# A change to a kernel

A Trainium2 kernel in Tile. Each change is traced through the code before it is run; then its result is given, and at the end why.

## The inputs

From the reference program:

~~~python
D_MODEL = 1024
BATCH = 1
SEQ = 256
DEPTH = 2
CTX_LEN = 256
GRID_W = 64
N_HEADS = 8
Q_LORA = 384
KV_LORA = 256
QK_NOPE = 64
QK_ROPE = 32
V_DIM = 64
QK_DIM = QK_NOPE + QK_ROPE
ROPE_BASE = 10000.0
Q_BLOCK = 128
F_GROUPS = 4
F_GROUP_W = 128
F_WIDTH = F_GROUPS * F_GROUP_W
RNN_WIDTH = 512
RNN_HEADS = 8
RNN_BLOCK = RNN_WIDTH // RNN_HEADS
RNN_CONV = 4
LRU_C = 8.0
D_FF = 2816
FFN_CONV = 3
N_BRANCH = 3
N_MOD = 6
EPS = 1e-6
IN_SIZES = (Q_LORA, KV_LORA, QK_ROPE, F_WIDTH, RNN_WIDTH, RNN_WIDTH, N_BRANCH * D_MODEL)
D_IN = Q_LORA + KV_LORA + QK_ROPE + F_WIDTH + 2 * RNN_WIDTH + N_BRANCH * D_MODEL
kernel_name = 'hybrid_mla_fnet_rglru_prefix_dit'
_drawn_inputs = setup_inputs
def setup_inputs(seed: int = 0) -> dict:
    key = jax.random.key(seed)
    ks = jax.random.split(key, 40)
    f32 = jnp.float32
    L, D = DEPTH, D_MODEL
    def nrm(k, shape, scale):
        return jax.random.normal(k, shape, f32) * scale
    def gain(k, shape):
        return 1.0 + 0.02 * jax.random.normal(k, shape, f32)
    u = jax.random.uniform(ks[20], (L, 2, RNN_WIDTH), f32, 0.9, 0.999)
    s = u ** (1.0 / LRU_C)
    rg_lambda = jnp.log(s) - jnp.log1p(-s)
    return {
        'x': nrm(ks[0], (BATCH, SEQ, D), 1.0),
        'c': nrm(ks[1], (BATCH, D), 1.0),
        'ctx': nrm(ks[2], (BATCH, CTX_LEN, D), 1.0),
        'c_ctx': nrm(ks[3], (D,), 1.0),
        'w_ada': nrm(ks[4], (L, D, N_MOD * D), 0.02),
        'b_ada': nrm(ks[5], (L, N_MOD * D), 0.02),
        'norm_mix': gain(ks[6], (L, D)),
        'norm_ffn': gain(ks[7], (L, D)),
        'w_in': nrm(ks[8], (L, D, D_IN), D ** -0.5),
        'q_norm': gain(ks[9], (L, Q_LORA)),
        'kv_norm': gain(ks[10], (L, KV_LORA)),
        'w_uq': nrm(ks[11], (L, Q_LORA, N_HEADS, QK_DIM), Q_LORA ** -0.5),
        'w_ukv': nrm(ks[12], (L, KV_LORA, N_HEADS, QK_NOPE + V_DIM), KV_LORA ** -0.5),
        'w_o_attn': nrm(ks[13], (L, N_HEADS * V_DIM, D), (N_HEADS * V_DIM) ** -0.5),
        'w_o_fourier': nrm(ks[14], (L, F_WIDTH, D), F_WIDTH ** -0.5),
        'rnn_conv_w': nrm(ks[15], (L, RNN_CONV, RNN_WIDTH), RNN_CONV ** -0.5),
        'rnn_conv_b': nrm(ks[16], (L, RNN_WIDTH), 0.02),
        'rg_w_a': nrm(ks[17], (L, 2, RNN_HEADS, RNN_BLOCK, RNN_BLOCK), RNN_BLOCK ** -0.5),
        'rg_b_a': nrm(ks[18], (L, 2, RNN_WIDTH), 0.02),
        'rg_w_x': nrm(ks[19], (L, 2, RNN_HEADS, RNN_BLOCK, RNN_BLOCK), RNN_BLOCK ** -0.5),
        'rg_b_x': nrm(ks[21], (L, 2, RNN_WIDTH), 0.02),
        'rg_lambda': rg_lambda,
        'w_o_rnn': nrm(ks[22], (L, RNN_WIDTH, D), RNN_WIDTH ** -0.5),
        'w_out': nrm(ks[23], (L, D, D), D ** -0.5),
        'w_up': nrm(ks[24], (L, D, 2 * D_FF), D ** -0.5),
        'ffn_conv_w': nrm(ks[25], (L, FFN_CONV, 2 * D_FF), FFN_CONV ** -0.5),
        'ffn_conv_b': nrm(ks[26], (L, 2 * D_FF), 0.02),
        'w_down': nrm(ks[27], (L, D_FF, D), D_FF ** -0.5),
        'final_norm': gain(ks[28], (D,)),
    }
def setup_inputs(seed=0):
    import zlib
    import numpy as np
    out = dict(_drawn_inputs(seed))
    spreads = {}
    factors = {'norm_mix': 3.616,
     'norm_ffn': 5.232,
     'q_norm': 8.0,
     'kv_norm': 8.0,
     'rg_b_a': 8.0,
     'rg_b_x': 8.0,
     'ffn_conv_b': 5.361,
     'final_norm': 2.696}
    for name, (base, spread) in spreads.items():
        noise = np.random.default_rng([zlib.crc32(name.encode()), seed]).standard_normal(out[name].shape)
        drawn = base * np.exp(spread * noise) if base else spread * noise
        out[name] = __import__('jax').numpy.asarray(drawn.astype(out[name].dtype))
    for name, factor in factors.items():
        out[name] = (out[name] * factor).astype(out[name].dtype)
    return out
~~~

## The kernel

This version passes the check below. Parts that the changes do not touch are left out, as marked.

~~~python
import math
from contextlib import ExitStack, contextmanager
import numpy as np
import concourse.bass as bass
import concourse.tile as tile
from concourse import mybir
from concourse.masks import make_identity
from concourse._compat import with_exitstack
F32 = mybir.dt.float32
F32R = mybir.dt.float32r
AF = mybir.ActivationFunctionType
ALU = mybir.AluOpType
AX = mybir.AxisListType
P = 128
RATE = 0.5
ATT = dict(sc=2, pt=1, mm=3, pv=1)
AHEAD = 1
D = 1024
SEQ = 256
CTX = 256
T = CTX + SEQ
DEPTH = 2
HEADS = 8
QL = 384
KVL = 256
NOPE = 64
ROPE = 32
VD = 64
GRID_W = 64
FG = 4
FW = 512
RNN = 512
DFF = 2816
NF = DFF // P
EPS = 1e-6
SCALE = (NOPE + ROPE) ** -0.5
C_CQ, C_CKV, C_KR, C_UF, C_UR, C_UG, C_GL = 0, 384, 640, 672, 1184, 1696, 2208
def constants():
    inv = (10000.0 ** (-np.arange(8, dtype=np.float32) / np.float32(8))).astype(np.float32)
    pos = np.arange(SEQ)
    row = (pos // GRID_W).astype(np.float32)
    col = (pos % GRID_W).astype(np.float32)
    ang = np.concatenate([row[:, None] * inv, col[:, None] * inv], axis=-1).astype(np.float32)
    c, s = np.cos(ang.astype(np.float64)).T, np.sin(ang.astype(np.float64)).T
    rot = np.zeros((64, T))
    rot[:32, :CTX] = 1.0
    rot[:32, CTX:] = np.concatenate([c, c])
    rot[32:, CTX:] = np.concatenate([-s, s])
    one = np.ones((64, T))
    rope = np.stack([np.concatenate([one, rot]), np.concatenate([rot, one])]).astype(np.float32)
    n = np.arange(SEQ)
    a = 2 * np.pi * ((n[:, None] * n[None, :]) % SEQ) / SEQ
    dft_l = np.concatenate([np.cos(a), np.sin(a)], axis=1) / math.sqrt(SEQ)
    n = np.arange(P)
    a = 2 * np.pi * ((n[:, None] * n[None, :]) % P) / P
    dft_c = np.concatenate([np.cos(a), -np.sin(a)], axis=1) / math.sqrt(P)
    sel = (np.arange(64)[:, None] % 32 == np.arange(P)[None, :] % 32).astype(np.float32)
    return {"rope": rope, "dft_l": dft_l.astype(np.float32), "dft_c": dft_c.astype(np.float32), "sel": sel}
@with_exitstack
def backbone(ctx: ExitStack, tc: tile.TileContext, a: dict, out: bass.AP):
    nc = tc.nc
    const = ctx.enter_context(tc.tile_pool(name="const", bufs=1))
    par = ctx.enter_context(tc.tile_pool(name="par", bufs=2))
    small = ctx.enter_context(tc.tile_pool(name="small", bufs=4))
    wp = ctx.enter_context(tc.tile_pool(name="wp", bufs=3))
    count = [0]
    def nm(s):
        count[0] += 1
        return f"{s}_{count[0]}"
    where = {}
    def slot(s, tag="n", dtype=F32R, w=512):
        pool, bufs = where[tag]
        return pool.tile([P, w], dtype, tag=tag, name=nm(s), bufs=bufs)
    def pair(s, tag, w=512):
        return slot(s + "h", tag, w=w), slot(s + "l", tag, w=w)
    @contextmanager
    def phase(name, **tags):
        with tc.tile_pool(name=nm(name), bufs=1, reuse_waits="tile") as pool:
            was = {t: where.get(t) for t in tags}
            where.update({t: (pool, n) for t, n in tags.items()})
            yield
            where.update(was)
    bank_of = {}
    @contextmanager
    def banks(alias={}, **tags):
        with tc.tile_pool(name=nm("banks"), bufs=1, space=bass.MemoryType.PSUM, reuse_waits="tile") as pool:
            was = dict(bank_of)
            bank_of.update({t: (pool, t, n) for t, n in tags.items()})
            bank_of.update({t: (pool, u, tags[u]) for t, u in alias.items()})
            yield
            bank_of.clear()
            bank_of.update(was)
    def bank(s, tag=None):
        pool, t, n = bank_of[tag or s]
        return pool.tile([P, 512], F32, tag=t, name=nm(s), bufs=n)
    def mm(o, lhsT, rhs, start, stop):
        nc.tensor.matmul(o, lhsT, rhs, start=start, stop=stop)
    def gemm(o, parts):
        n = len(parts)
        for i, (wh, wl, xh, xl) in enumerate(parts):
            mm(o, wh, xh, i == 0, False)
            mm(o, wh, xl, False, False)
            mm(o, wl, xh, False, i == n - 1)
    def copy(eng, out, in_):
        if eng is nc.scalar:
            nc.scalar.copy(out, in_)
        else:
            eng.tensor_copy(out, in_)
    def split(hi, lo, src, lo_eng=None, hi_eng=None):
        copy(hi_eng or nc.scalar, hi, src)
        (lo_eng or nc.vector).tensor_tensor(lo, src, hi, op=ALU.subtract)
    def chunk(src, kt, c, tag="raw"):
        t = slot("raw", tag, F32, 2048)
        v = t[:, : kt * c].rearrange("p (k c) -> p k c", c=c)
        tc.keep_in_program_order(nc.sync.dma_start(v, src))
        return v
    def chain(*gens):
        for g in gens:
            yield from g
    ticks = []
    def load(src, kt, c):
        if ticks:
            ticks[0]()
        return chunk(src.rearrange("(k p) c -> p k c", p=P), kt, c)
    wmode = {"hi": [nc.scalar], "lo": [nc.vector], "n": 0}
    def wunit(kt, c):
        return [
            wp.tile([P, 1024], F32R, tag=t, name=nm(t))[:, : kt * c].rearrange("p (k c) -> p k c", c=c) for t in ("wh", "wl")
        ]
    def wsplit(h, lo, v):
        n = wmode["n"]
        split(h, lo, v, wmode["lo"][n % len(wmode["lo"])], wmode["hi"][n % len(wmode["hi"])])
    def unit(v):
        h, lo = wunit(v.shape[1], v.shape[2])
        wsplit(h, lo, v)
        wmode["n"] += 1
        return h, lo
    def columns(w, c0, c1):
        kt = w.shape[0] // P
        for c in range(c0, c1, 256):
            n = min(256, c1 - c)
            v = load(w[:, c : c + n], kt, n)
            for j in range(0, n, P):
                yield unit(v[:, :, j : j + P])
    def run(main, side=None, every=1):
        while True:
            left = side is not None and next(side, True) is None
            for _ in range(every):
                if next(main, True) is not None and not left:
                    return
    def zip_steps(*gens):
        for g in gens:
            yield from g
    ctx.enter_context(phase("all", h=16, n=3, s=2, acc=1, raw=3))
    ctx.enter_context(banks(e=1))
    ident = const.tile([P, P], F32, tag="ident", name="ident")
    make_identity(nc, ident)
    ones = const.tile([P, P], F32, tag="ones", name="ones")
    nc.gpsimd.memset(ones, 1.0)
    eps = const.tile([P, 1], F32, tag="eps", name="eps")
# ... lines 161 to 166 left out
    cvec = const.tile([P, 8, 32], F32, tag="cvec", name="cvec")
    nc.gpsimd.memset(cvec, 0.0)
    nc.scalar.activation(cvec[:, :, 0:2], pc[:, 0:16].rearrange("p (s k) -> p k s", s=2), AF.Silu)
    xr = [const.tile([P, T], F32, tag=f"xr{j}", name=f"xr{j}") for j in range(8)]
    def load_tokens():
        toks = [chunk(a[n][0].rearrange("(k p) c -> p k c", p=P), 2, D, "first") for n in ("ctx", "x")]
        for j in range(8):
            pt = bank("pt", "lat")
            for tt in range(4):
                nc.tensor.transpose(pt[:, tt * P : (tt + 1) * P], toks[tt // 2][:, tt % 2, j * P : (j + 1) * P], ident)
            copy((nc.vector, nc.scalar)[j % 2], xr[j], pt)
    def load_tables():
        for e in range(2):
            nc.gpsimd.dma_start(rope[e], a["rope"][e])
        nc.gpsimd.dma_start(s32[0], a["sel"])
    rope = [const.tile([P, T], F32, tag=f"rope{e}", name=f"rope{e}") for e in range(2)]
    s32 = []
    sel = const.tile([64, P], F32R, tag="sel", name="sel")
    def params(l, eng, tag="raw", w=2048):
# ... lines 186 to 204 left out
        def fetch(i):
            r = 0
            for name, src, k in packs[i]:
                eng.dma_start(rows4[r : r + k, i, :], src)
                r += k
        def spread_out(i):
            n = sum(g[2] for g in packs[i])
            pp = bank("pp", "e")
            tc.keep_in_program_order(nc.tensor.transpose(pp[:, 0:n], rows4[0:n, i, :], ident[0:n, 0:n]))
            cols = par.tile([P, n], F32, tag=f"cols{i}", name=nm("cols"))
            nc.vector.tensor_copy(cols, pp[:, 0:n])
            r = 0
            for name, src, k in packs[i]:
                col[name] = cols[:, r : r + k]
                r += k
# ... lines 220 to 230 left out
        sm = lambda s: small.tile([P, 8], F32, tag="sp", name=nm(s), bufs=8)
# ... lines 232 to 253 left out
        cpos = par.tile([P, 8], F32, tag="cpos", name=nm("cpos"))
        nc.vector.tensor_scalar(cpos, sp, 8.0, None, op0=ALU.mult)
        cneg = par.tile([P, 8], F32, tag="cneg", name=nm("cneg"))
        nc.vector.tensor_scalar(cneg, sp, -8.0, None, op0=ALU.mult)
        col["cpos"], col["cneg"] = cpos, cneg
        yield
    def ada_steps(l, blk, col, res, tag="raw"):
        pa = bank("pa", "e")
        for k in range(8):
# ... lines 263 to 278 left out
        yield
    def ada_half(l, blk, hf, col, res, tag):
        pa = bank("pa", "lat")[:, 0:256]
        w = a["w_ada"][l][:, blk * 2048 : (blk + 1) * 2048].rearrange("(i q p) (c f) -> p i q c f", p=P, q=2, c=2)
# ... lines 283 to 301 left out
    def spread(steps, rate):
        n = [0.0]
        def tick():
            n[0] += rate
            while n[0] >= 1.0:
                n[0] -= 1.0
                next(steps, None)
        ticks[:] = [tick]
    def emit(steps, n=1 << 30):
        for _ in range(n):
            if next(steps, True):
                return
    def gains(scale, g, fs=(slice(0, 8),), t=None):
        if t is None:
            t = par.tile([P, 2, 8], F32, tag="gain", name=nm("gain"), bufs=2)
        for f in fs:
            gb = g[:, f].unsqueeze(1).to_broadcast([P, 2, f.stop - f.start])
            nc.vector.scalar_tensor_tensor(t[:, :, f], scale[:, :, f], 1.0, gb, op0=ALU.add, op1=ALU.mult)
        return t
    class SumSquares:
        def __init__(self, count, n, apart=1):
            self.summed, self.n, self.terms = count - apart, n, []
        def add(self, i, t, eng=nc.gpsimd, r=None):
            r = r or slice(0, self.n)
            apart = i - self.summed + 1
            if i == 0 or apart <= 0 or len(self.terms) == apart:
                sq = slot("sq", "s" if i else "acc", F32)
                if i == 0 or apart > 0:
                    self.terms.append(sq)
            else:
                sq = self.terms[apart]
            nc.scalar.activation(sq[:, r], t[:, r], AF.Square)
            if i > 0 and apart <= 0:
                eng.tensor_tensor(self.terms[0][:, r], self.terms[0][:, r], sq[:, r], op=ALU.add)
        def inv_rms(self, width, r=None):
# ... lines 337 to 343 left out
            r = small.tile([P, 4], F32, tag="r", name=nm("r"))[:, 0:ntt]
# ... lines 345 to 348 left out
        def inv_rms_rows(self, width, r=None):
            r = self.inv_rms(width, r)
            ntt = r.shape[1]
            rb = bank("rb")[:, 0 : ntt * P]
            for i in range(ntt):
                mm(rb[:, i * P : (i + 1) * P], r[:, i : i + 1].to_broadcast([P, P]), ident, True, True)
            return rb
    def modulate(j, h, r, rb, gain, shift):
        s, f = r.start // CTX, slot("hf", "n", F32)
        g, b = gain[:, s, j : j + 1], shift[:, s, j : j + 1]
        nc.vector.scalar_tensor_tensor(f[:, r], xr[j][:, r], g, rb, op0=ALU.mult, op1=ALU.mult)
        nc.scalar.activation(h[0][:, r], f[:, r], AF.Identity, bias=b)
        nc.vector.scalar_tensor_tensor(h[1][:, r], f[:, r], b, h[0][:, r], op0=ALU.add, op1=ALU.subtract)
    def streams(t0):
        return [slice(s * CTX, (s + 1) * CTX) for s in range(t0 // CTX, 2)]
    def modulated(hs, squares, t0, scale, col, shift, norm="norm_ffn"):
        rbs = []
        def emit_stream(r):
            rbs.append((r, squares.inv_rms_rows(D, slice(r.start - t0, r.stop - t0))))
            if r.stop == T:
                gain = gains(scale, col[norm])
                hs.extend(pair("h", "h") for _ in range(8))
                for r, rb in rbs:
                    for j, h in enumerate(hs):
                        modulate(j, h, r, rb, gain, shift)
        return emit_stream
    def normed(tiles, g, width, n, tag):
        sq = SumSquares(len(tiles), n)
        for i, t in enumerate(tiles):
            sq.add(i, t[:, 0:n], nc.vector)
        rb = sq.inv_rms_rows(width)
        res = []
        for i, t in enumerate(tiles):
            f = slot("nf", "n", F32)
            nc.vector.scalar_tensor_tensor(f[:, 0:n], t[:, 0:n], g[:, i : i + 1], rb, op0=ALU.mult, op1=ALU.mult)
            hi, lo = pair("n", tag, n)
            split(hi, lo, f[:, 0:n])
            res.append((hi, lo))
        return res
    def project(u, xs, r, parts=None, tag="mm"):
        hv, lv = u
        o = bank("proj", tag)[:, 0 : r.stop - r.start]
        for q in parts or [r]:
            oq = o[:, q.start - r.start : q.stop - r.start]
            gemm(oq, [(hv[:, k, :], lv[:, k, :], xs[k][0][:, q], xs[k][1][:, q]) for k in range(len(xs))])
        return o
    ALL = slice(0, T)
    def mixer(l, col, ada_cols, last, h, tiles_of, steps, squares, first, then, open_banks):
        t0 = CTX if last else 0
        W = T - t0
        NS = W // CTX
        X, Y = slice(t0, T), slice(0, W)
        w_in = a["w_in"][l]
        def latents():
            v2 = slot("raw", "raw", F32, 2048)[:, 0:1280].rearrange("p (k c) -> p k c", c=160)
            vs = []
            for half in range(2):
                r = slice(half * 512, (half + 1) * 512)
                vs.append(load(w_in[r, 0:512], 4, 512))
                nc.sync.dma_start(
                    v2[:, 4 * half : 4 * half + 4, :], w_in[r, 512:672].rearrange("(k p) c -> p k c", p=P)
                )
                yield
            parts = ((0, 0, P, ALL), (1, P, P, ALL), (0, P, 64, ALL), (2, 0, P, X), (2, P, P, X), (1, 0, P, X))
            os, us = [], []
            def units(half):
                uh, ul = wunit(4, 192)
                v = v2[:, 4 * half : 4 * half + 4, :]
                for d0, c0, w in ((0, 0, 160), (160, 144, 16), (176, 128, 16)):
                    wsplit(uh[:, :, d0 : d0 + w], ul[:, :, d0 : d0 + w], v[:, :, c0 : c0 + w])
                us[:] = [(uh, ul), unit(vs[half][:, :, 256:512]), unit(vs[half][:, :, 0:256])]
            def partial(half, i):
                ui, c0, m, r = parts[i]
                c = slice(c0, c0 + m)
                qs = streams(0) if l > 0 and half == 0 and r.start == 0 else [r]
                for q in qs:
                    o = os[i][:, q.start - r.start : q.stop - r.start]
                    for k in range(4):
                        (hh, hl), first, end = h[4 * half + k], half == 0 and k == 0 and q is qs[0], half == 1 and k == 3
                        mm(o, us[ui][0][:, k, c], hh[:, q], first, False)
                        mm(o, us[ui][0][:, k, c], hl[:, q], False, False)
                        mm(o, us[ui][1][:, k, c], hh[:, q], False, end)
            def evacuated(i, tag):
                t = slot("lr", tag, F32, parts[i][3].stop - parts[i][3].start)
                copy(nc.scalar, t, os[i])
                return t
            units(0)
            yield
            os[:] = [bank("lat")[0 : p[2], 0 : p[3].stop - p[3].start] for p in parts]
            tiles_of(0)
            yield
            tiles_of(1)
            for i in range(6):
                partial(0, i)
            yield
            units(1)
            for i in range(3):
                partial(1, i)
            ckv = [evacuated(1, "pt"), evacuated(0, "pt")]
            ckvn = normed(ckv, col["kv_norm"], KVL, T, "ckvn")
            for i in range(3, 6):
                partial(1, i)
            kf = slot("kf", "n", F32)
            nc.vector.tensor_tensor(kf[0:64, :], os[2], rope[1][0:64, :], op=ALU.mult)
            krh, krl = pair("kr", "pr")
            split(krh[0:64, :], krl[0:64, :], kf[0:64, :])
            o = bank("krot", "rb")
            mm(o, sel, krh[0:64, :], True, False)
            mm(o, sel, krl[0:64, :], False, True)
            keys = []
            for i in range(nkeys):
                two = []
                for e in range(2):
                    hi, lo = pair("k", "key")
                    r = slice(64, 128) if e == 0 else slice(0, 64)
                    split(hi[r, :], lo[r, :], o[r, :])
                    two.append((hi, lo))
                keys.append(two)
            cq = [evacuated(i, "att") for i in (3, 4, 5)]
            lats.extend((cq, ckvn, keys))
            yield
        def fourier():
            U = []
            for half in range(2):
                v = load(w_in[:, C_UF + half * 256 : C_UF + (half + 1) * 256], 8, 256)
                us = [unit(v[:, 0:4, :]), unit(v[:, 4:8, :])]
                f = slice(half * 256, (half + 1) * 256)
                for i in range(W // P):
                    r = slice(t0 + i * P, t0 + (i + 1) * P)
                    o = bank("uf", "mg")[:, 0:256]
                    gemm(
                        o,
                        [
                            (h[k][0][:, r], h[k][1][:, r], us[k // 4][0][:, k % 4, :], us[k // 4][1][:, k % 4, :])
                            for k in range(8)
                        ],
                    )
                    if half == 0:
                        U.append(pair("U", "U" if last else "M"))
                    split(U[i][0][:, f], U[i][1][:, f], o)
            v = load(a["dft_l"], 2, 512)
            dl = []
            for k in range(2):
                dl.append(pair("dl", "ri"))
                split(*dl[k], v[:, k, :])
            v = load(a["dft_c"], 1, 256)
            dch, dcl = pair("dc", "av")
            split(dch[:, 0:256], dcl[:, 0:256], v[:, 0, :])
            res = []
            for g in range(FG):
                r = slice(g * P, (g + 1) * P)
                hi, lo = pair("f", "br", W)
                for s in range(NS):
                    o = bank("fa", "mg")
                    gemm(o, [(U[2 * s + k][0][:, r], U[2 * s + k][1][:, r], *dl[k]) for k in range(2)])
                    ah, al = slot("ah", "hd"), slot("al", "gw")
                    split(ah, al, o)
                    o = bank("ff", "mg")[:, 0:256]
                    gemm(
                        o,
                        [
                            (dch[:, c], dcl[:, c], ah[:, 2 * c.start : 2 * c.stop], al[:, 2 * c.start : 2 * c.stop])
                            for c in (slice(0, P), slice(P, 2 * P))
                        ],
                    )
                    c = slice(s * CTX, (s + 1) * CTX)
                    split(hi[:, c], lo[:, c], o)
                res.append((hi, lo))
            return res
        def attention(att, cq, ckvn, keys):
            vals, heads, cqn = {}, {}, []
            def values(hf):
                v = load(a["w_ukv"][l].rearrange("d h e -> d (h e)")[:, hf * 512 : (hf + 1) * 512], 2, 512)
                kvh, kvl = wunit(2, 512)
                v4, h4, l4 = [w.rearrange("p k (h e) -> p k h e", e=VD) for w in (v, kvh, kvl)]
                for z in range(2):
                    wsplit(h4[:, :, 4 * z : 4 * z + 4, :], l4[:, :, 4 * z : 4 * z + 4, :], v4[:, :, z::2, :])
                vals[hf] = []
                for tt in range(4):
                    r = slice(tt * P, (tt + 1) * P)
                    o = bank("v", "mm")[:, 0:256]
                    gemm(o, [(ckvn[k][0][:, r], ckvn[k][1][:, r], kvh[:, k, 256:], kvl[:, k, 256:]) for k in range(2)])
                    if tt % 2 == 0:
                        hi, lo = pair("v", "val")
                    c = slice((tt % 2) * 256, (tt % 2 + 1) * 256)
                    split(hi[:, c], lo[:, c], o)
                    vals[hf].append((hi[:, c], lo[:, c]))
                return kvh, kvl
            def nopes(p, kvh, kvl):
                o = bank("kn", "mm")
                c = slice((p % 2) * P, (p % 2 + 1) * P)
                gemm(o, [(kvh[:, k, c], kvl[:, k, c], *ckvn[k]) for k in range(2)])
                kp = keys[p % nkeys]
                split(kp[0][0][0:64, :], kp[0][1][0:64, :], o[0:64, :])
                split(kp[1][0][64:128, :], kp[1][1][64:128, :], o[64:128, :])
            def queries(p):
                v = load(a["w_uq"][l].rearrange("d h e -> d (h e)")[:, p * 192 : (p + 1) * 192], 3, 192)
                qh, ql = wunit(3, 256)
                for d0, c0, w in (
                    (0, 0, 96), (96, 80, 16), (112, 64, 16),
                    (128, 160, 32), (160, 176, 16), (176, 160, 16), (192, 96, 64),
                ):
                    wsplit(qh[:, :, d0 : d0 + w], ql[:, :, d0 : d0 + w], v[:, :, c0 : c0 + w])
                for e in range(2):
                    c = slice(e * P, (e + 1) * P)
                    o = project((qh[:, :, c], ql[:, :, c]), cqn, Y)
                    f = slot("qf", "n", F32)
                    nc.vector.tensor_tensor(f[:, Y], o, rope[e][:, X], op=ALU.mult)
                    hi, lo = pair("q", "q", W)
                    split(hi, lo, f[:, Y], nc.gpsimd)
                    heads[p, e] = (hi, lo)
            def scores(p, e, s):
                nk = T if s == NS - 1 else CTX
                qh, ql = heads[p, e]
                kh, kl = keys[p % nkeys][e]
                probs = []
                for i in range(2):
                    o = bank("sc")[:, 0:nk]
                    r = slice(s * CTX + i * P, s * CTX + (i + 1) * P)
                    gemm(o, [(qh[:, r], ql[:, r], kh[:, 0:nk], kl[:, 0:nk])])
                    mx = small.tile([P, 1], F32, tag="mx", name=nm("mx"))
                    nc.vector.reduce_max(mx, o, axis=AX.X)
                    nmx = small.tile([P, 1], F32, tag="nmx", name=nm("nmx"))
                    nc.vector.tensor_scalar(nmx, mx, -SCALE, None, op0=ALU.mult)
                    pr = slot("pr", "pr", F32)
                    sm = small.tile([P, 1], F32, tag="sm", name=nm("sm"))
                    nc.scalar.activation(pr[:, 0:nk], o, AF.Exp, bias=nmx, scale=SCALE, accum_out=sm)
                    rs = small.tile([P, 1], F32, tag="rs", name=nm("rs"))
                    nc.vector.reciprocal(rs, sm)
                    nc.vector.tensor_scalar(pr[:, 0:nk], pr[:, 0:nk], rs, None, op0=ALU.mult)
                    probs.append(pr)
                return probs, nk // P
            def transposed(probs, nkt):
                pts = []
                for k2 in range(nkt // 2):
                    o = bank("pt")
                    for z in range(2):
                        for i in range(2):
                            kt = 2 * k2 + z
                            c = slice(z * 256 + i * P, z * 256 + (i + 1) * P)
                            nc.tensor.transpose(o[:, c], probs[i][:, kt * P : (kt + 1) * P], ident)
                    hi, lo = pair("pt", "pt")
                    split(hi, lo, o)
                    pts.append((hi, lo))
                return pts, nkt
            pvs = {}
            def weighted(pts, nkt, p, e, s):
                if s == 0:
                    pvs[e] = bank("pv")
                    if e == 0:
                        att.append(pair("at", "att", W))
                dst = pvs[e][0:VD, s * CTX : (s + 1) * CTX]
                cv = slice(((p % 2) * 2 + e) * VD, ((p % 2) * 2 + e + 1) * VD)
                for kt in range(nkt):
                    hi, lo = pts[kt // 2]
                    z = slice((kt % 2) * 256, (kt % 2 + 1) * 256)
                    vh, vl = vals[p // 2][kt]
                    mm(dst, vh[:, cv], hi[:, z], kt == 0, False)
                    mm(dst, vh[:, cv], lo[:, z], False, False)
                    mm(dst, vl[:, cv], hi[:, z], False, kt == nkt - 1)
                if s == NS - 1:
                    r = slice(e * VD, (e + 1) * VD)
                    split(att[p][0][r, :], att[p][1][r, :], pvs[e][0:VD, Y])
                    emit(steps, 1 if last else 2)
            kv = values(0)
            nopes(0, *kv)
            cqn.extend(normed(cq, col["q_norm"], QL, W, "cqn"))
            queries(0)
            items = [(p, e, s) for p in range(4) for e in range(2) for s in range(NS)]
            per = 2 * NS
            sc, tr = {}, {}
            for k in range(len(items) + 2):
                if k < len(items):
                    sc[k] = scores(*items[k])
                if 0 <= k - 1 < len(items):
                    tr[k - 1] = transposed(*sc.pop(k - 1))
                p = k // per + 1
                if k % per == AHEAD and p < 4:
                    if p % 2 == 0:
                        kv = values(p // 2)
                    nopes(p, *kv)
                    queries(p)
                if k >= 2:
                    weighted(*tr.pop(k - 2), *items[k - 2])
                yield
        def recurrent(res):
            cw, cb = col["conv_w"], col["conv_b"]
            def gate_weights(j):
                wh, wl = pair("gw", "gw")
                v = par.tile([P, 4, 64], F32, tag="rg", name=nm("rg"), bufs=1)
                for g, name in enumerate(("rg_w_a", "rg_w_x")):
                    for d in range(2):
                        nc.sync.dma_start(
                            v[:, 2 * g + d, :], a[name][l][d, 2 * j : 2 * j + 2].rearrange("h i o -> (h i) o")
                        )
                nc.gpsimd.memset(wh.bitcast(F32), 0.0)
                nc.gpsimd.memset(wl.bitcast(F32), 0.0)
                h3, l3 = [x.rearrange("p (g o) -> p g o", g=4) for x in (wh, wl)]
                for r in (slice(0, 64), slice(64, 128)):
                    split(h3[r, :, r], l3[r, :, r], v[r], nc.vector, nc.vector)
                return wh, wl
            gw = gate_weights(0)
            for j in range(4):
                wh, wl = gw
                v = slot("raw", "raw", F32, 2048).rearrange("p (z k c) -> p z k c", z=2, c=P)
                for z, c in enumerate((C_UR, C_UG)):
                    c += j * P
                    nc.sync.dma_start(v[:, z], w_in[:, c : c + P].rearrange("(k p) c -> p k c", p=P))
# ... lines 657 to 661 left out
                for k, w in ((1, cw[:, 4 + j : 5 + j]), (0, cw[:, j : j + 1])):
                    d = 2 - k
                    nc.vector.scalar_tensor_tensor(
                        u3[:, :, d:], o3[:, :, : 256 - d], w, u3[:, :, d:], op0=ALU.mult, op1=ALU.add
                    )
                nc.vector.scalar_tensor_tensor(
                    u3[:, :, :255], o3[:, :, 1:], cw[:, 12 + j : 13 + j], u3[:, :, :255], op0=ALU.mult, op1=ALU.add
                )
                ug = slot("gug", "ug", F32, W)
                nc.scalar.activation(ug[:, Y], og, AF.Gelu_apprx_tanh)
                uh, ul = pair("uu", "u")
                split(uh, ul, u)
                rs, gs, av = {}, {}, {}
                for d in range(2):
                    for g, bias, dst in ((0, col["rg_b_a"], rs), (1, col["rg_b_x"], gs)):
                        o = bank("gt", "rc")
                        c = slice((2 * g + d) * P, (2 * g + d + 1) * P)
                        gemm(o, [(wh[:, c], wl[:, c], uh, ul)])
                        dst[d] = slot("ri", "ri", F32)
                        nc.scalar.activation(dst[d], o, AF.Sigmoid, bias=bias[:, 4 * d + j : 4 * d + j + 1])
                if j < 3:
                    gw = gate_weights(j + 1)
                for d in range(2):
                    dj, r, gi = 4 * d + j, rs[d], gs[d]
                    av[d] = slot("av", "av", F32)
                    nc.scalar.activation(av[d], r, AF.Exp, scale=col["cneg"][:, dj : dj + 1])
                    nc.scalar.activation(r, r, AF.Tanh, scale=col["cpos"][:, dj : dj + 1])
                    a2 = slot("a2", "hd", F32)
                    nc.gpsimd.tensor_tensor(a2, av[d], av[d], op=ALU.mult)
                    nc.vector.scalar_tensor_tensor(r, a2, 1.0, r, op0=ALU.add, op1=ALU.mult)
                    nc.gpsimd.tensor_tensor(gi, gi, u, op=ALU.mult)
                for d in range(2):
                    r, gi, ad = rs[d], gs[d], av[d]
                    nc.scalar.activation(r, r, AF.Sqrt)
                    nc.vector.tensor_tensor(gi, gi, r, op=ALU.mult)
                    if d == 0:
                        nc.vector.tensor_tensor_scan(r, ad, gi, 0.0, op0=ALU.mult, op1=ALU.add)
                    else:
                        for q, init in ((slice(0, CTX), 0.0), (slice(CTX, T), r[:, 0:1])):
                            nc.vector.tensor_tensor_scan(
                                r[:, q][:, ::-1], ad[:, q][:, ::-1], gi[:, q][:, ::-1], init, op0=ALU.mult, op1=ALU.add
                            )
                y = slot("y", "hd", F32)
                nc.gpsimd.tensor_tensor(y[:, Y], rs[0][:, X], rs[1][:, X], op=ALU.add)
                nc.vector.tensor_tensor(y[:, Y], y[:, Y], ug[:, Y], op=ALU.mult)
                hi, lo = pair("y", "br", W)
                split(hi, lo, y[:, Y], nc.gpsimd)
                res.append((hi, lo))
                yield
        M, merged = [None] * 8, []
        def merge(b, br, wo, gofs):
            for mp in range(4):
                gu = columns(w_in, gofs + mp * 256, gofs + (mp + 1) * 256)
                sg = []
                for _ in range(2):
                    o = project(next(gu), h, X, None, "mg")
                    g = slot("sg", "M" if b == 0 else "sg", F32, W)
                    nc.scalar.activation(g, o, AF.Sigmoid)
                    sg.append(g)
                wu = unit(load(a[wo][l][:, mp * 256 : (mp + 1) * 256], 4, 256))
                for z in range(2):
                    m = 2 * mp + z
                    c = slice(z * P, (z + 1) * P)
                    o = project((wu[0][:, :, c], wu[1][:, :, c]), br, Y, None, "mg")
                    g = sg[z]
                    nc.vector.tensor_tensor(g, o, g, op=ALU.mult)
                    if b == 0:
                        M[m] = g
                    elif b == 1:
                        nc.gpsimd.tensor_tensor(M[m], M[m], g, op=ALU.add)
                    else:
                        nc.vector.tensor_tensor(M[m], M[m], g, op=ALU.add)
                        hi, lo = slot("mh", "br", w=W), slot("ml", "att", w=W)
                        split(hi, lo, M[m])
                        merged.append((hi, lo))
                yield
        nkeys = 2
        def project_out():
            held = []
            for m, u in enumerate(columns(a["w_out"][l], 0, D)):
                held.append((m, u))
                if m < 6:
                    finish(held, merged, [Y], ada_cols[1][:, :, 0:8], t0, squares)
                elif m == 7:
                    first()
                    finish(held, merged, ranges(t0), ada_cols[1][:, :, 0:8], t0, squares, None, then)
        att, rnn, lats = [], [], []
        lat = latents()
        for _ in range(3):
            next(lat)
            yield
        lat_banks = open_banks()
        for _ in range(2):
            next(lat)
            yield
        with phase("mix", att=8):
            if last:
                tags = dict(key=8, val=4, cqn=6, ckvn=4, q=6, pr=4, pt=8)
            else:
                tags = dict(key=8, val=4, cqn=6, ckvn=4, q=4, pr=4, pt=6)
            with phase("mla", **tags):
                next(lat)
                lat_banks.close()
                with banks(dict(rb="mm"), **ATT):
                    run(attention(att, *lats))
            tags = dict(M=8, br=12, sg=2, gw=2, u=3, ri=4, av=2, hd=2, ug=1)
            if last:
                tags.update(U=4, br=16, gw=4, u=4, ri=7, av=3, hd=4)
            with phase("branch", **tags), banks(dict(rb="rc", out="mg"), mg=3, rc=4):
                four = fourier()
                wmode["hi"] = [nc.vector]
                if last:
                    spread(steps, RATE)
                run(zip_steps(merge(0, four, "w_o_fourier", C_GL + D), merge(1, att, "w_o_attn", C_GL)), recurrent(rnn), 2)
                wmode["hi"] = [nc.scalar]
                run(merge(2, rnn, "w_o_rnn", C_GL + 2 * D))
                emit(steps)
                ticks.clear()
                project_out()
    def residual(m, o, gate, t0, q):
        for r in streams(t0):
            s, y = r.start // CTX, slice(r.start - t0, r.stop - t0)
            if q.start <= y.start < q.stop:
                nc.vector.scalar_tensor_tensor(
                    xr[m][:, r], o[:, y], gate[:, s, m : m + 1], xr[m][:, r], op0=ALU.mult, op1=ALU.add
                )
    def ranges(t0):
        return [slice(r.start - t0, r.stop - t0) for r in streams(t0)]
    def finish(held, xs, qs, gate, t0, squares, also=None, then=None):
        os = [bank("out")[:, 0 : T - t0] for _ in held]
        for q in qs:
            for (m, (uh, ul)), o in zip(held, os):
                gemm(o[:, q], [(uh[:, k, :], ul[:, k, :], xs[k][0][:, q], xs[k][1][:, q]) for k in range(len(xs))])
                residual(m, o, gate, t0, q)
                squares.add(m, xr[m][:, t0:], r=q)
                if also:
                    also(m)
            if then:
                then(slice(q.start + t0, q.stop + t0))
        held.clear()
    def ahead(units, n=1):
        return chain([next(units) for _ in range(n)], units)
    def ffn(l, col, ada_cols, last, h, ups, steps, squares, first, then):
        t0 = CTX if last else 0
        W = T - t0
        X, Y = slice(t0, T), slice(0, W)
# ... lines 808 to 813 left out
        def conv(o, f, name):
            c = slot(name, "c", F32, W)
            nc.scalar.activation(c, o, AF.Identity, scale=fw[1][:, f : f + 1], bias=fb[:, f : f + 1])
            c3, o3 = [x.rearrange("p (s t) -> p s t", t=CTX) for x in (c, o)]
            nc.vector.scalar_tensor_tensor(
                c3[:, :, 1:], o3[:, :, :255], fw[0][:, f : f + 1], c3[:, :, 1:], op0=ALU.mult, op1=ALU.add
            )
            nc.vector.scalar_tensor_tensor(
                c3[:, :, :255], o3[:, :, 1:], fw[2][:, f : f + 1], c3[:, :, :255], op0=ALU.mult, op1=ALU.add
            )
            return c
        def down(k0, k1):
            held, gate = [], ada_cols[2][:, :, 8:16]
            for m in range(8):
                v = load(a["w_down"][l][k0 * P : k1 * P, m * P : (m + 1) * P], k1 - k0, P)
                if k1 == NF:
                    held.append((m, unit(v)))
                    if m < 6:
                        finish(held, gT[k0:k1], [Y], gate, t0, squares, to_tokens if last else None)
                    elif m == 7:
                        if steps:
                            emit(steps)
                            first()
                        finish(held, gT[k0:k1], ranges(t0), gate, t0, squares, to_tokens if last else None, then)
                else:
                    units = []
                    for x in range(0, k1 - k0, 7):
                        y = min(x + 7, k1 - k0)
                        uh, ul = unit(v[:, x:y, :])
                        units += [(uh[:, i, :], ul[:, i, :]) for i in range(y - x)]
                    o = bank("down", "mm")[:, Y]
                    gemm(o, [(*units[k - k0], *gT[k]) for k in range(k0, k1)])
                    residual(m, o, gate, t0, Y)
        with phase("ffn", gT=32, c=8), banks(dict(out="mm"), mm=5, rb=2):
            for i in range(0, NF, 2):
                rs = streams(t0) if i == 0 else None
                us = [conv(project(next(ups), h, X, rs), i + z, "up") for z in range(2)]
                for z in range(2):
                    g = conv(project(next(gts), h, X, rs), NF + i + z, "gate")
                    nc.scalar.activation(g, g, AF.Gelu_apprx_tanh)
                    nc.gpsimd.tensor_tensor(g, g, us[z], op=ALU.mult)
                    hi, lo = pair("gT", "gT", W)
                    split(hi, lo, g)
                    gT.append((hi, lo))
                if i == 12:
# ... lines 859 to 861 left out
    fn = const.tile([P, 8], F32, tag="fn", name="fn")
    ys = []
    def to_tokens(j):
        if not ys:
            ys.extend([slot("y", "h", F32) for _ in range(2)] for _ in range(2))
        f = slot("yf", "n", F32)
        nc.vector.tensor_scalar(f[:, 0:SEQ], xr[j][:, CTX:], fn[:, j : j + 1], None, op0=ALU.mult)
        pt = bank("yt", "rb")
        for i in range(2):
            nc.tensor.transpose(pt[:, i * P : (i + 1) * P], f[:, i * P : (i + 1) * P], ident)
        for i in range(2):
            c = slice((j % 4) * P, (j % 4 + 1) * P)
            copy((nc.vector, nc.scalar)[i], ys[i][j // 4][:, c], pt[:, i * P : (i + 1) * P])
    columns_of = [{} for _ in range(DEPTH)]
    adas = [[par.tile([P, 2, 16], F32, tag=f"ada{b}", name=nm("ada")) for b in range(3)] for _ in range(DEPTH)]
    ada = lambda l, b: ada_steps(l, b, columns_of[l], adas[l][b])
    def latent_banks():
        stack = ExitStack()
        stack.enter_context(banks(lat=6, rb=1))
        return stack
# ... lines 882 to 885 left out
    gain = par.tile([P, 2, 8], F32, tag="gain", name=nm("gain"), bufs=2)
    def first_tiles(half):
        gains(adas[0][0][:, :, 8:16], columns_of[0]["norm_mix"], (slice(4 * half, 4 * half + 4),), gain)
        shift = adas[0][0][:, :, 0:8]
        for j in range(4 * half, 4 * half + 4):
            (hi, lo), n0, hf = h[j], first_n[j], slot("hf", "n", F32)
            for s in range(2):
                q = slice(s * CTX, (s + 1) * CTX)
                g, b = gain[:, s, j : j + 1], shift[:, s, j : j + 1]
                nc.vector.tensor_scalar(hf[:, q], n0[:, q], g, b, op0=ALU.mult, op1=ALU.add)
                nc.scalar.activation(hi[:, q], n0[:, q], AF.Identity, scale=g, bias=b)
            nc.vector.tensor_tensor(lo, hf, hi, op=ALU.subtract)
    def first_up(l):
        ups.append(ahead(columns(a["w_up"][l], 0, DFF)))
    h_ffn, sq_ffn, ups, then = [], SumSquares(8, T, 2), [], []
    mix = mixer(0, columns_of[0], adas[0], False, h, first_tiles, chain(ada(0, 1), ada(0, 2)), sq_ffn, lambda: first_up(0), lambda r: then[0](r), lambda: lat_banks)
# ... lines 902 to 931 left out
    def final_gains():
        rows = slot("fr", "s", F32)[0:8, 0:P]
        nc.gpsimd.dma_start(rows, a["final_norm"].rearrange("(r p) -> r p", p=P))
        yield
        pf = bank("pf", "e")
        tc.keep_in_program_order(nc.tensor.transpose(pf[:, 0:8], rows, ident[0:8, 0:8]))
        nc.vector.tensor_copy(fn, pf[:, 0:8])
        yield
# ... lines 940 to 945 left out
    mix = mixer(
        1, columns_of[1], adas[1], True, h_mix, lambda half: None, steps_mix, sq_ffn,
        lambda: ups1.append(ahead(columns(a["w_up"][1], 0, DFF))), to_ffn, latent_banks,
    )
# ... lines 950 to 961 left out
_INS = [
# ... lines 963 to 966 left out
def kernel(**inputs):
# ... lines 968 to 973 left out
    for n, v in data.items():
        arrays[f"in_{n}_dram"] = v
        aps[n] = nc.dram_tensor(f"in_{n}_dram", v.shape, mybir.dt.from_np(v.dtype), kind="ExternalInput").ap()
    out = nc.dram_tensor("out_0_dram", (1, SEQ, D), F32, kind="ExternalOutput").ap()
# ... lines 978 to 982 left out
~~~

## The check

Each version is built for the chip and then run in the instruction-level simulator with its race detector on. The run must end, and the outputs must be finite and agree with the reference within bounds. A version can fail by a data race, a semaphore race, a deadlock, NaN or inf, wrong values, a read of memory that it has not written, or a refusal by the build. The simulator fills memory that was never written with NaN and refuses most reads of bytes that still belong to an earlier tile. Tile gives a tile its slot at its first write; tiles of one tag take their slots in the order in which the code first writes them, while other ready work may be reordered; a deadlock over slots is found when the kernel is built. The race detector takes semaphore waits and drains, with what follows from them, as order. Queue order serves between TensorE's matmuls and transposes, except in the row-tile case below; on another engine it does not order a compute instruction's write after an earlier compute instruction's read, whatever the distance. It also counts as data races, when nothing orders them, two engines on one PSUM bank and 32-partition quadrant, reads included; two matmuls from different row tiles of one tiling mode into one bank and quadrant; and two Pool instructions in which different Q7 cores both read or both write the same 16 partitions, the cores being counted from each operand's start partition. A wait on an engine's compute instruction covers its earlier compute instructions. Most reads of SBUF or PSUM bytes last written under another tensor's name are refused, padding included.

## Change 1, to the kernel above

~~~diff
--- before.py
+++ after.py
@@ -15,6 +15,8 @@
 RATE = 0.5
 ATT = dict(sc=2, pt=1, mm=3, pv=1)
 AHEAD = 1
+FILL0 = 2
+FILLS = (4,)
 D = 1024
 SEQ = 256
 CTX = 256
@@ -26,6 +28,7 @@
 NOPE = 64
 ROPE = 32
 VD = 64
+HALF = SEQ // 2
 GRID_W = 64
 FG = 4
 FW = 512
@@ -50,7 +53,7 @@
     rope = np.stack([np.concatenate([one, rot]), np.concatenate([rot, one])]).astype(np.float32)
     n = np.arange(SEQ)
     a = 2 * np.pi * ((n[:, None] * n[None, :]) % SEQ) / SEQ
-    dft_l = np.concatenate([np.cos(a), np.sin(a)], axis=1) / math.sqrt(SEQ)
+    dft_l = np.concatenate([np.cos(a)[:, : HALF + 1], np.sin(a)[:, 1:HALF]], axis=1) / math.sqrt(SEQ)
     n = np.arange(P)
     a = 2 * np.pi * ((n[:, None] * n[None, :]) % P) / P
     dft_c = np.concatenate([np.cos(a), -np.sin(a)], axis=1) / math.sqrt(P)
@@ -467,15 +470,14 @@
             cq = [evacuated(i, "att") for i in (3, 4, 5)]
             lats.extend((cq, ckvn, keys))
             yield
-        def fourier():
-            U = []
+        def features(U, tag, where):
             for half in range(2):
                 v = load(w_in[:, C_UF + half * 256 : C_UF + (half + 1) * 256], 8, 256)
                 us = [unit(v[:, 0:4, :]), unit(v[:, 4:8, :])]
                 f = slice(half * 256, (half + 1) * 256)
                 for i in range(W // P):
                     r = slice(t0 + i * P, t0 + (i + 1) * P)
-                    o = bank("uf", "mg")[:, 0:256]
+                    o = bank("uf", where)[:, 0:256]
                     gemm(
                         o,
                         [
@@ -484,38 +486,60 @@
                         ],
                     )
                     if half == 0:
-                        U.append(pair("U", "U" if last else "M"))
+                        U.append(pair("U", tag))
                     split(U[i][0][:, f], U[i][1][:, f], o)
-            v = load(a["dft_l"], 2, 512)
+                    yield
+        def fourier(U):
+            v = load(a["dft_l"], 2, SEQ)
             dl = []
             for k in range(2):
-                dl.append(pair("dl", "ri"))
-                split(*dl[k], v[:, k, :])
+                hi, lo = pair("dl", "ri")
+                split(hi[:, 0:SEQ], lo[:, 0:SEQ], v[:, k, :])
+                dl.append((hi[:, 0:SEQ], lo[:, 0:SEQ]))
             v = load(a["dft_c"], 1, 256)
             dch, dcl = pair("dc", "av")
             split(dch[:, 0:256], dcl[:, 0:256], v[:, 0, :])
-            res = []
-            for g in range(FG):
-                r = slice(g * P, (g + 1) * P)
-                hi, lo = pair("f", "br", W)
-                for s in range(NS):
-                    o = bank("fa", "mg")
-                    gemm(o, [(U[2 * s + k][0][:, r], U[2 * s + k][1][:, r], *dl[k]) for k in range(2)])
-                    ah, al = slot("ah", "hd"), slot("al", "gw")
-                    split(ah, al, o)
-                    o = bank("ff", "mg")[:, 0:256]
+            def positions(two):
+                o = bank("fa", "mg")
+                for z, (g, s) in enumerate(two):
+                    r = slice(g * P, (g + 1) * P)
                     gemm(
-                        o,
-                        [
-                            (dch[:, c], dcl[:, c], ah[:, 2 * c.start : 2 * c.stop], al[:, 2 * c.start : 2 * c.stop])
-                            for c in (slice(0, P), slice(P, 2 * P))
-                        ],
+                        o[:, z * SEQ : (z + 1) * SEQ],
+                        [(U[2 * s + k][0][:, r], U[2 * s + k][1][:, r], *dl[k]) for k in range(2)],
                     )
-                    c = slice(s * CTX, (s + 1) * CTX)
-                    split(hi[:, c], lo[:, c], o)
-                res.append((hi, lo))
+                ah, al = slot("ah", "hd"), slot("al", "gw")
+                split(ah, al, o)
+                return ah, al
+            def channels(two, ah, al):
+                o = bank("ff", "mg").rearrange("p (z n) -> p z n", z=2)
+                ah, al = [x.rearrange("p (z n) -> p z n", z=2) for x in (ah, al)]
+                cos, sin = slice(0, P), slice(P, 2 * P)
+                for c, n, t in (
+                    (cos, slice(0, HALF), F32R), (sin, slice(HALF, SEQ), F32R), (cos, slice(HALF, HALF + 1), F32)
+                ):
+                    w, x = [y[:, c].bitcast(t) for y in (dch, dcl)], [y[:, :, n].bitcast(t) for y in (ah, al)]
+                    gemm(o[:, :, n], [(*w, *x)])
+                f2 = slot("ff", "n", F32)
+                f = f2.rearrange("p (z n) -> p z n", z=2)
+                nc.scalar.copy(f[:, :, 0 : HALF + 1], o[:, :, 0 : HALF + 1])
+                nc.vector.tensor_tensor(
+                    f[:, :, SEQ - 1 : HALF : -1], f[:, :, 1:HALF], o[:, :, HALF + 1 :], op=ALU.subtract
+                )
+                nc.vector.tensor_tensor(f[:, :, 1:HALF], f[:, :, 1:HALF], o[:, :, HALF + 1 :], op=ALU.add)
+                for z in range(0, 2, NS):
+                    hi, lo = pair("f", "br", W)
+                    split(hi, lo, f2[:, z * CTX : z * CTX + W], nc.gpsimd)
+                    res.append((hi, lo))
+            res, was = [], None
+            work = [(g, s) for g in range(FG) for s in range(NS)]
+            for i in range(0, len(work), 2):
+                now = (work[i : i + 2], *positions(work[i : i + 2]))
+                if was:
+                    channels(*was)
+                was = now
+            channels(*was)
             return res
-        def attention(att, cq, ckvn, keys):
+        def attention(att, cq, ckvn, keys, fill):
             vals, heads, cqn = {}, {}, []
             def values(hf):
                 v = load(a["w_ukv"][l].rearrange("d h e -> d (h e)")[:, hf * 512 : (hf + 1) * 512], 2, 512)
@@ -610,6 +634,7 @@
                     r = slice(e * VD, (e + 1) * VD)
                     split(att[p][0][r, :], att[p][1][r, :], pvs[e][0:VD, Y])
                     emit(steps, 1 if last else 2)
+            emit(fill, FILL0)
             kv = values(0)
             nopes(0, *kv)
             cqn.extend(normed(cq, col["q_norm"], QL, W, "cqn"))
@@ -628,6 +653,8 @@
                         kv = values(p // 2)
                     nopes(p, *kv)
                     queries(p)
+                if k in FILLS:
+                    emit(fill, 2)
                 if k >= 2:
                     weighted(*tr.pop(k - 2), *items[k - 2])
                 yield
@@ -754,7 +781,8 @@
         for _ in range(2):
             next(lat)
             yield
-        with phase("mix", att=8):
+        U = []
+        with phase("mix", att=8, **(dict(U=4) if last else {})):
             if last:
                 tags = dict(key=8, val=4, cqn=6, ckvn=4, q=6, pr=4, pt=8)
             else:
@@ -763,12 +791,16 @@
                 next(lat)
                 lat_banks.close()
                 with banks(dict(rb="mm"), **ATT):
-                    run(attention(att, *lats))
+                    fill = features(U, "U", "mm") if last else iter(())
+                    run(attention(att, *lats, fill))
+                    emit(fill)
             tags = dict(M=8, br=12, sg=2, gw=2, u=3, ri=4, av=2, hd=2, ug=1)
             if last:
-                tags.update(U=4, br=16, gw=4, u=4, ri=7, av=3, hd=4)
+                tags.update(br=16, gw=4, u=4, ri=7, av=3, hd=4)
             with phase("branch", **tags), banks(dict(rb="rc", out="mg"), mg=3, rc=4):
-                four = fourier()
+                if not last:
+                    emit(features(U, "M", "mg"))
+                four = fourier(U)
                 wmode["hi"] = [nc.vector]
                 if last:
                     spread(steps, RATE)
~~~

### Trace

1. The diff, hunk by hunk.
 - New constants: `FILL0 = 2`, `FILLS = (4,)`, `HALF = 128`.
 - `dft_l` shrinks from 512 to 256 columns.
 - `fourier` gives its projection to a generator `features(U, tag, where)`: raw chunks, `wh`/`wl` units, a bank of tag `where`, U tiles.
 - `fourier(U)` uses half tables (`ri`), `positions` (`mg`, `hd`, `gw`) and `channels` (`mg`, `n`, `br`).
 - `attention` takes `fill` and emits it twice.
 - `mix` holds `U=4` when last; the `branch` tags lose it.
 - The callers change to match.

2. Table. `np.cos(a)[:, : HALF + 1]` gives columns n = 0..128, which is 129 columns. `np.sin(a)[:, 1:HALF]` gives n = 1..127, which is 127. Together they make 256, so the array is [256, 256]. `load(a["dft_l"], 2, SEQ)` views it as [128, 2, 256], and each `dl` fills columns 0:256 of a 512-wide tile and stores only that slice. The unwritten half is never read.

3. Mathematics. Cosine sums are even in n and sine sums odd. With E(n) the cosine part and O(n) the part through `-np.sin`, f(n) = E(n)+O(n) and f(256-n) = E(n)-O(n), for n = 1..127. Sin vanishes at 0 and 128, so f(0) = E(0) and f(128) = E(128). In a 256-wide block, columns 0..128 carry cosine sums and column 128+n carries sine sum n.

4. `positions`. With z = 0 the gemm fills `o[:, 0:256]`, with z = 1 `o[:, 256:512]`. Does the second start harm the first? The Trainium skill's PSUM page says that the first matmul of a group clears the whole bank's written bits but not its data. The z = 0 group has finished by then (k = 0, 1, three matmuls each), so nothing more accumulates there. All 512 columns are written before `split(ah, al, o)`.

5. `channels` matmuls. Pass 1: cosine weights on columns 0:128 of each block, giving E(0..127). Pass 2: sine weights on columns 128:256. Column 128 there is a cosine sum, so its product is meaningless but finite; columns 129..255 give O(1..127). Pass 3: cosine weights on 128:129, with start=True on its first matmul, overwrites column 128 with E(128), and the next two accumulate on it. Its bit clearing touches only finished groups. Output is [128, 2, 128] or [128, 2, 1] inside one bank; TensorE runs the passes in order. In pass 3 both operands are bitcast to F32, the same 4 bytes under the same tile, as `wh.bitcast(F32)` does for the memsets. A one-column fp32 matmul with a step of 256 is an ordinary shape.

6. Folding. ScalarE copies columns 0:129 to `f`. The first VectorE op writes `SEQ - 1 : HALF : -1`, indices 255 down to 129, 127 elements, from `f[1:128]` and `o[129:256]`, both 127. Element one gives f(255) = E(1)-O(1); the last, f(129) = E(127)-O(127). The second op adds O to `f[1:128]` in place, element for element. Does its write overtake the earlier read of those bytes? Tile records read and write dependencies between instructions and adds the wait. Output and input of the first op do not overlap. One input each is in PSUM, within the PSUM page's limit of one. All 256 columns of each block have a writer: 1 and 2..127 by copy and add, 0 and 128 by copy, 129..255 by the mirror.

7. Results. With NS = 2, `range(0, 2, 2)` gives one pair, W = 512: both streams of g. With NS = 1 it gives two pairs of 256, groups g and g+1 in order. `res` reaches four entries either way, 8 `br` tiles of 12 or 16. The low half goes to GpSimd, whose operands `lo`, `f2`, `hi` are all in SBUF. The order copy, mirror, add and split uses one `n` slot out of 3.

8. Pipelined slots in `fourier`. `positions` runs one ahead, so two ah/al sets live: `hd` 2 or 4, `gw` 2 or 4. At the third `positions`, ah needs the first's slot; `channels` on the first was emitted before it. `mg` has 3 banks for fa and ff. `gate_weights(0)` takes `gw` after the last al is read. The 4 `dl` tiles fit `ri`, the 2 `dc` tiles `av`.

9. Generator control. `emit` returns on a true value; a yield gives None, so two emits run two steps and exhaustion gives True. When last, W/P = 2, so FILL0 runs half 0 (i = 0, 1) and k = 4 runs half 1. Eight items make k run 0..9, so 4 is reached, and `emit(fill)` only finishes. For layer 0, `iter(())` ends at once, and `emit(features(U, "M", "mg"))` runs all eight steps, with 8 M tiles. Parameter `where` shadows the dictionary only in `features`; `slot` keeps its own.

10. Deadlock over `wh`/`wl` at k = 4? Three slots. At k = 3 `values(1)` takes one (kv), `queries(2)` one; kv stays live until `nopes(3, *kv)` at k = 5. Half 1 needs two units: the first takes the third slot, the second may take the queries' slot, free once their projections are done. If it had to wait for kv's slot instead, uf0 and uf1 would open two `mm` banks using the first unit, and kn would take the third of `mm=3`; `nopes(3)` needs neither uf result, so kv would still be released. There is no cycle either way. At FILL0 the two units are consumed before kv is written.

11. Space and banks. In the last layer, `mla` is 68 KiB by widths (key 16, val 8, cqn 6, ckvn 8, q 6, pr 8, pt 16); with U's 8 it is 76. `branch` with U was and remains 79, so the peak does not move. PSUM in attention is 2+1+3+1 plus `e`, 8 banks, unchanged. U now lives in `mix` across both inner phases, and `h` is still held for `merge`.

12. Parts of `attention`, `scores`, `merge` and `recurrent` are listed as partly left out; nothing printed depends on unseen lines.

13. Weighing. No fault was found. The riskiest new access is column 128 of `o`, filled with a wrong product by pass 2; `(cos, slice(HALF, HALF + 1), F32)` restarts it before the copy. The remaining doubts are the reversed slice with bounds and slot order at k = 4. The forecast is a pass.

Verdict before the run: it passes the check (chance of passing: 84 in 100).

### Result

The version passed the check.

## Why change 1 passed

A near version deadlocked:

~~~text
DeadlockException: Deadlock detected!
Tile rg_1754_9007 (needed by I-9008, InstDMACopy from kernel.py::668) is waiting for a slot of tag 'rg' of pool 'par' (bufs=1); all of that tag's slots are held by rg_1732_8898.
Tile wh_1464_7868 (needed by I-7870, InstTensorCopy from kernel.py::109) is waiting for a slot of tag 'wh' of pool 'wp' (bufs=3); all of that tag's slots are held by wh_1429_7734, wh_1431_7738, wh_1437_7773.
Tile raw_1572_8255 (needed by I-8256, InstDMACopy from kernel.py::118) is waiting for a slot of tag 'raw' of pool 'all_1' (bufs=3); all of that tag's slots are held by raw_1463_7866, raw_1505_8001, raw_1560_8196.
[cut]
~~~

From that version to this one:

~~~diff
--- before.py
+++ after.py
@@ -16,6 +16,6 @@
 ATT = dict(sc=2, pt=1, mm=3, pv=1)
 AHEAD = 1
-FILL0 = 1
-FILLS = (2, 4, 6)
+FILL0 = 2
+FILLS = (4,)
 D = 1024
 SEQ = 256
@@ -655,5 +655,5 @@
                     queries(p)
                 if k in FILLS:
-                    next(fill, None)
+                    emit(fill, 2)
                 if k >= 2:
                     weighted(*tr.pop(k - 2), *items[k - 2])
~~~

The easiest place to break is the three `wh`/`wl` slots, because one half of `features` builds two units, `us`, that both of its `i` steps read. In this version `FILL0 = 2` emits both steps before `values(0)`, and `emit(fill, 2)` at k = 4 emits both steps of half 1. No half is left open across a later `wunit`.

The near version had `FILL0 = 1` and `next(fill, None)`. Counting names from the message, `wh_1429` and `wh_1431` are the half's two units. Bank, U pair and raw chunk follow, then `wh_1437` is the unit of `values(0)`. `raw_1463` and `wh_1464` are `queries(0)`, the fourth unit.

The first two units wait for the second uf step, which the code emits only at k = 2. The third waits for `nopes(1)` at k = 1. Both take `mm` banks after the banks of `queries(0)`, and tiles of one tag are first written in code order, so neither can go first. The `raw` line is probably a consequence; the `rg` link is not fully shown.

The rule is the slot rule stated under the check; the holders come from the message and the order from the code.

On a chip. No chip run of this version is shown, and a pass in the simulator leaves that open.

The trace in hindsight. Step 12 is false: of the four functions it names, only `recurrent` has lines left out, and its printed code uses `u`, `u3`, `o3` and `og`, which no printed line defines. Step 10 decided the case: it counts the units at k = 4 and notes that the FILL0 units are read before kv in code order. It stops short of the tight point, `queries(0)`, which needs a fourth unit and gets one only because half 0 is already complete. Its branch about waiting for kv's slot, with uf0 and uf1 opening banks on the first unit, is a guess and is not run; q2's slot is freed without help from the fill. Recounted sums agree: 68, 76 and 79 KiB, 127 mirrored elements, k from 0 to 9. Step 13 ranked column 128 first, above slot order. The pass settles the reversed slice and the one-column F32 matmul in the simulator only, and the slot doubt when the kernel is built.

To carry over. When a generator that builds weight tiles is interleaved with other users of the same tag, check at each pause whether a later step still reads them, and count the live tiles, plus other held ones, against `bufs` at the next first write.
